# A change to a kernel

A Trainium2 kernel in raw Bass. Each change is traced through the code before it is run; then its result is given, and at the end why.

## The inputs

From the reference program:

~~~python
D_MODEL = 1024
BATCH = 1
SEQ = 256
DEPTH = 1
RW_HEAD_DIM = 64
RW_WIDTH = D_MODEL // 2
RW_HEADS = RW_WIDTH // RW_HEAD_DIM
RW_DECAY_RANK = 64
RW_ICLR_RANK = 64
RW_GATE_RANK = 128
RW_GN_EPS = 64e-5
RET_QK_DIM = 64
RET_QK_WIDTH = D_MODEL // 2
RET_HEADS = RET_QK_WIDTH // RET_QK_DIM
RET_V_DIM = 2 * RET_QK_DIM
RET_V_WIDTH = RET_HEADS * RET_V_DIM
RET_CHUNK = 128
ROPE_BASE = 10000.0
RET_GN_EPS = 1e-5
D_FF = 2816
CONV_WIDTH = 3
RMS_EPS = 1e-6
RW_SIZES = (RW_WIDTH, RW_WIDTH, RW_WIDTH, RW_DECAY_RANK, RW_ICLR_RANK, RW_GATE_RANK)
RET_SIZES = (RET_QK_WIDTH, RET_QK_WIDTH, RET_V_WIDTH, RET_V_WIDTH)
RW_COLS = sum(RW_SIZES)
RET_COLS = sum(RET_SIZES)
IN_SIZES = (RW_COLS, RET_COLS, D_MODEL, D_MODEL)
IN_COLS = sum(IN_SIZES)
DEPTH_2 = 2
N_A_LAYERS = DEPTH_2 // 2
N_B_LAYERS = DEPTH_2 - N_A_LAYERS
SSM_EXPAND = 2
D_INNER = SSM_EXPAND * D_MODEL
SSM_HEAD_DIM = 64
SSM_HEADS = D_INNER // SSM_HEAD_DIM
SSM_GROUPS = 4
SSM_HPG = SSM_HEADS // SSM_GROUPS
def setup_inputs(seed=0):
    out = dict(first_inputs(seed))
    for name, value in second_inputs(seed + 1).items():
        if name != "x":
            out[name + "_2"] = value
    return out
def setup_inputs(seed=0):
    import zlib
    import numpy as np
    out = dict(_drawn_inputs(seed))
    spreads = {}
    factors = {'rw_w2': 8.0,
     'rw_lnx_b': 8.0,
     'ffn_conv_b': 6.115,
     'ssm_conv_b_2': 3.968,
     'kv_norm_w_2': 8.0,
     'k_norm_w_2': 8.0,
     'attn_norm_w_2': 8.0,
     'q_norm_w_2': 8.0,
     'attn_sinks_2': 34.393,
     'ple_norm_w_2': 8.0}
    for name, (base, spread) in spreads.items():
        noise = np.random.default_rng([zlib.crc32(name.encode()), seed]).standard_normal(out[name].shape)
        drawn = base * np.exp(spread * noise) if base else spread * noise
        out[name] = jnp.asarray(drawn.astype(out[name].dtype))
    for name, factor in factors.items():
        out[name] = (out[name] * factor).astype(out[name].dtype)
    return out
~~~

## The kernel

This version passes the check below. Parts that the changes do not touch are left out, as marked.

~~~python
from contextlib import ExitStack
import numpy as np
import concourse.bass as bass
from concourse import mybir
F32 = mybir.dt.float32
F32R = mybir.dt.float32r
I32 = mybir.dt.int32
ALU = mybir.AluOpType
ACT = mybir.ActivationFunctionType
AX = mybir.AxisListType
P = 128
D = 1024
KT = D // P
T = 256
# ... lines 15 to 32 left out
    before = np.where(col > row, 0.0, NEG)
# ... lines 34 to 46 left out
def weight_units():
    out = []
    def turned(name, w, c0, cols, first=0):
        for j in range(first, cols // 256):
            out.append((f"{name}{j}", w, 0, KT, c0 + 256 * j, 256))
# ... lines 52 to 54 left out
    def deep(name, w, n):
        for t in range(0, n, 2):
            out.append((f"{name}{t // 2}", w, t * P, 2, 0, D))
    for j in RW:
        out.append((f"rw{j}", "w_in", 0, KT, 256 * j, 256))
    for n, name in enumerate(["q", "k", "v0", "v1", "g0", "g1", "s0", "s1", "s2", "s3"]):
        rows("r" + name, "w_in", 1792 + 512 * n)
    deep("brw", "w_branch_rw", 4)
    deep("bret", "w_branch_ret", 8)
    deep("wo", "w_out", 8)
    for j in range(11):
        for part, c0 in (("g", 0), ("v", 2816)):
            out.append((f"up{j}{part}", "ffn_w_up", 0, KT, c0 + 256 * j, 256))
    deep("dn", "ffn_w_down", 22)
    turned("xbc", "ssm_in_w_2", 2048, 1536)
    out.append(("dt", "ssm_in_w_2", 0, KT, 5120, 32))
# ... lines 71 to 74 left out
    def embed(m):
        out.append((f"pp{m}", f"ple_proj_w_2:{m}", 0, 2, 0, D))
# ... lines 77 to 93 left out
QUARTERS.update({"R": 2, ("scores", 0): 4, ("scores", 1): 4, "o": 6, "yT": 6, "end": 8})
# ... lines 95 to 115 left out
def build(nc, io, out, where, ncols):
    ctx = ExitStack()
    with ctx:
# ... lines 119 to 121 left out
        def sem(name):
            if name not in sems:
                sems[name] = ctx.enter_context(nc.semaphore(name))
            return sems[name]
# ... lines 126 to 134 left out
        postw = sb("postw", [P, D])
        rowp = sb("rowp", [P, 64 + 64 + 16 + 32 * 3])
        h = sb("h", [P, 2, D])
        xT = (sb("xT_upper", [P, KT, T], F32R), sb("xT_lower", [P, KT, T], F32R))
# ... lines 139 to 141 left out
        arena = sb("arena", [P, ARENA])
# ... lines 143 to 148 left out
        def ar(at, *shape, of=arena):
            n = int(np.prod(shape))
            v = of[:, at:at + n]
            if len(shape) == 2:
                v = v.rearrange("p (a b) -> p a b", a=shape[0])
            if len(shape) == 3:
                v = v.rearrange("p (a b c) -> p a b c", a=shape[0], b=shape[1])
            if len(shape) == 4:
                v = v.rearrange("p (a b c d) -> p a b c d", a=shape[0], b=shape[1], c=shape[2])
            return v
# ... lines 159 to 166 left out
        def two(at, at2, *shape):
            return ar(at, *shape, of=split_arena), ar(at2, *shape, of=split_arena)
        hs = ar(0, 2, D)
# ... lines 170 to 176 left out
        vrow, yrow = ar(17424, 2, 512), ar(5648, 2, 512)
# ... lines 178 to 181 left out
        ex, ex2, ex3 = ar(18960, 4, 256), ar(19984, 4, 256), ar(21008, 4, 256)
        lor = ar(22032, 2, 256)
        inv, invT, t1, lk = ar(23056, 8, P), ar(24080, 8, P), ar(25104, 8, P), ar(11280, 8, P)
        mid = ar(25616, 8)
        yrw = ar(16400, 4, T)
        yrwT = two(15376, 12304, 4, T)
        vr, gr = h, ar(2048, 2, D)
        sg = ar(21520, 2, 2, D)
        qT, kTr = ar(6672, 4, T), ar(7696, 4, T)
        sT = ar(25104, 8, P)
        rst = ar(11280, 4, T)
        orow = ar(13328, 2, D)
        oT = two(2048, 4096, KT, T)
        ro = lora
        mrow, mT = ar(13328, 2, D), two(9232, 11280, KT, T)
        mtmp = ar(17424, 512)
        actT = two(2048, 7680, 22, T)
        acc = ar(13312, 2, 4, T)
        zrow = ar(2048, 2, 2048)
        xbc = ar(6144, 24, T)
        cbm = postw[:, :].rearrange("p (a b) -> p a b", a=2)
        xs = ar(12288, 2, 2048)
        cacc = ar(22528, 4, T)
        xd = ar(16384, 2, 2048)
        xdd = ar(20480, 2048)
        wT = ar(22528, 2, 8, P)
        eT2 = ar(24576, 2, 512)
        bR = ar(25600, 512)
        ss0 = ar(0, 4, 512)
        ygT = [two(6144 + 2048 * b, 7168 + 2048 * b, 4, T) for b in range(2)]
        prow, pT = ar(2048, 2, T), two(2560, 3072, 2, T)
        psg = ar(3584, 2, 512)
        xT2 = two(20480, 22528, KT, T)
        kvr = ar(4096, 2, 512)
        aq, ag = ar(5120, 2, D), ar(7168, 2, D)
        at1, at2 = ar(9216, 2, D), ar(11264, 2, D)
        aqr = ar(13312, 2, D)
        aqT = ar(15360, 2, 4, T)
        akT = ar(17408, 2, T)
        akr = ar(17920, 2, T)
        asb = ar(18432, 2, 512)
        aeT = ar(20480, 2, 512)
        ao = ar(21504, 2, D)
        aoT = two(9216, 11264, KT, T)
        ssq, rstd = sm(0, 4), sm(4, 4)
        mean, var, rs8 = sm(8, 2, 32), sm(72, 2, 32), sm(136, 2, 32)
# ... lines 228 to 276 left out
        def tiles(ap, n):
# ... lines 278 to 298 left out
        def emptied(eng, *keys):
            for key in keys:
                bank, n = use_of[key]
                eng.wait_ge(psum_emptied[bank], n)
# ... lines 303 to 311 left out
        def _(pe):
            mm = pe.matmul
            def turns(key, bank, ins):
                ps = take(pe, key, bank)
                for j, a in enumerate(ins):
                    m, n = a.shape
                    last = pe.transpose(ps[0:n, j * P:j * P + m], a, ident[0:m, 0:m])
                fill(last, key)
            def norm_turns(n):
                for i in range(2):
                    pe.wait_ge(sem("rows_scaled"), 2 * n + i + 1)
                    for q in range(2):
                        turns(("nT", n, i, q), (0 if n in (3, 5) else 4) + 2 * i + q, [hs[:, i, P * (4 * q + j):P * (4 * q + j + 1)]
# ... lines 325 to 329 left out
            def unit(name):
                n = index[name]
                pe.wait_ge(lowers, n + 1)
                return tiles(part(upper, PARTS, n), n), tiles(part(lower, LOADS, n), n)
# ... lines 334 to 342 left out
            every = slice(None)
            def turned(name, keys, banks, norm=None):
                w = unit(name)
                for c in range(2):
                    ps = take(pe, keys[c], banks[c])
                    for k in range(KT):
                        if norm is not None and c == 0 and k % 4 == 0:
                            xT_ready(norm, 2 + k // 2)
                        last = mm3(ps[:, 0:T], both(w, every, k, slice(c * P, c * P + P)), both(xT, every, k, every),
                                   k == 0, k == KT - 1)
                    fill(last, keys[c])
                used(name, key=keys[1])
            def deep_product(name, n, xt, key, banks, before={}):
                ps = {(i, f): take(pe, (key, i, f), banks + 2 * i + f) for i in range(2) for f in range(2)}
                for t in range(n):
                    if t in before:
                        before[t]()
                    if t % 2 == 0:
                        w = unit(f"{name}{t // 2}")
                    for i in range(2):
                        for f in range(2):
                            last = mm3(ps[i, f][:, :], both(xt, every, t, slice(i * P, i * P + P)),
                                       both(w, every, t % 2, slice(512 * f, 512 * f + 512)), t == 0, t == n - 1)
                            if t == n - 1:
                                fill(last, (key, i, f))
                    if t == n - 1:
                        used(f"{name}{t // 2}", key=(key, 1, 1))
                    elif t % 2:
                        used(f"{name}{t // 2}", last)
# ... lines 372 to 396 left out
            def dense(place):
                for m in range(*quarters[place]):
                    name, (half, r) = DENSE[m // 8], divmod(m % 8, 4)
                    i, kk = divmod(r, 2)
                    key = lambda t: (name, t)
                    if half == kk == 0:
                        dense_banks[i] = take(pe, key(i), 6 + i)
                    w = unit(f"{name}.{half}")
                    for k in (2 * kk, 2 * kk + 1):
                        last = mm3(dense_banks[i][:, :], both(xT, every, 4 * half + k, slice(i * P, i * P + P)),
                                   both(w, every, k, every), half + k == 0, half == 1 and k == 3)
                    if half and kk:
                        fill(last, key(i))
                    if i and kk:
                        used(f"{name}.{half}", *((last,) if half == 0 else (None, key(1))))
# ... lines 412 to 414 left out
            for m, j in enumerate(RW):
# ... lines 416 to 441 left out
                if m == 5:
                    pe.wait_ge(sem("knorm_wide"), 1)
                    for q in range(2):
                        ps = take(pe, ("kn", q), 4 + q)
                        for e in range(2):
                            p = 2 * q + e
                            for i in range(2):
                                last = mm(ps[:, T * e + P * i:T * e + P * i + P],
# ... lines 450 to 453 left out
            for q in range(2):
                ps = take(pe, ("bs", q), 4 + q)
                for e in range(2):
                    last = mm(ps[:, T * e:T * e + T], const("blk"), ex2[:, 2 * q + e, :], start=True, stop=True)
# ... lines 458 to 460 left out
            for i in range(2):
                turns(("vT", i), 2 + i, [pr[:, 8 + p, 1 + P * i:1 + P * i + P] for p in range(4)])
            dense("decayed")
            pe.wait_ge(sem("decayed"), 1)
            for n in range(2):
                if n == 0:
                    turns(("kbT", 0), 2, [kt[:, p, 0, :] for p in range(4)])
                    turns(("kbT", 1), 3, [bt[:, p, 0, :] for p in range(4)])
                for hd in range(8):
                    p, o = hd // 2, hd % 2
                    r = slice(64 * o, 64 * o + 64)
# ... lines 472 to 474 left out
                for o in range(2):
                    r = slice(64 * o, 64 * o + 64)
# ... lines 477 to 504 left out
                if n:
                    pe.wait_ge(sem("qk_rope"), 2)
                    for i in range(2):
                        turns(("qT", i), 2 * i, [qr[:, i, P * p:P * p + P] for p in range(4)])
                    for i in range(2):
                        turns(("kTr", i), 2 * i + 1, [kr[:, i, P * p:P * p + P] for p in range(4)])
# ... lines 511 to 532 left out
                for p in range(4):
                    if n:
                        mm(ps[:, P * p:P * p + P], zr[:, p, n, P:2 * P], s0[:, p, :], start=True, stop=False)
                    for o in range(2):
                        hd = 2 * p + o
                        c = slice(64 * hd, 64 * hd + 64)
# ... lines 539 to 541 left out
                if n == 0:
                    emptied(pe, ("kbT", 0), ("kbT", 1))
                    ps = take(pe, ("st",), 5)
                    for p in range(4):
                        c = slice(P * p, P * p + P)
# ... lines 547 to 550 left out
            def scores_of(n):
                for o in range(2):
                    r = slice(64 * o, 64 * o + 64)
# ... lines 554 to 578 left out
                    last = mm(ps[:, 256 * e:256 * e + 256], kr[:, 0, P * p:P * p + P], vr[:, 0, 256 * p:256 * p + 256],
                              start=True, stop=True)
                fill(last, ("R", g))
            dense("R")
            emptied(pe, ("qT", 0), ("qT", 1), ("kTr", 0), ("kTr", 1))
            scores_of(0)
            dense(("scores", 0))
            outputs_of(0)
            scores_of(1)
# ... lines 588 to 606 stand in the diff
            for i in range(2):
                for q in range(2):
                    turns(("mT", i, q), 4 + 2 * i + q, [mrow[:, i, P * (4 * q + j):P * (4 * q + j) + P] for j in range(4)])
            emptied(pe, *[("mT", i, q) for i in range(2) for q in range(2)])
            deep_product("wo", 8, mT, "wo", 0)
            norm_turns(1)
            for j in range(11):
                for v, name in enumerate("gv"):
                    b = 4 * (j % 2) + 2 * v
# ... lines 616 to 618 left out
            deep_product("dn", 22, actT, "dn", 0)
            norm_turns(2)
            def x_turns(q):
                pe.wait_ge(sem("xbc_ready"), 4 * q + 4)
                for i in range(2):
                    turns(("xsT", i, q), 4 + 2 * (q % 2) + i, [xbc[:, 4 * q + j, P * i:P * i + P] for j in range(4)])
            for j in range(12):
# ... lines 626 to 629 left out
                if j == 5:
                    ps = take(pe, ("dt",), 4)
                    w = unit("dt")
                    for i in range(2):
                        for k in range(KT):
                            last = mm3(ps[:, 32 * i:32 * i + 32], both(xT, every, k, slice(i * P, i * P + P)),
                                       both(w, every, k, every), k == 0, k == KT - 1)
# ... lines 637 to 646 left out
            def z_piece(j, half, i):
# ... lines 648 to 650 left out
                for k in range(4):
                    last = mm3(z_banks[j][i][:, :], both(xT, every, 4 * half + k, slice(i * P, i * P + P)),
# ... lines 653 to 660 left out
            def spread(z):
                g, n, hf = STEPS[z]
                ps = take(pe, ("bc", z), 4 + z % 2)
                mm(ps[:, :].rearrange("p (a b) -> p a b", a=4), masks[:, 0, :],
                   masks[:, 1, :].unsqueeze(1).broadcast_to([P, 4, P]), start=True, stop=False)
# ... lines 666 to 669 left out
                fill(last, ("bc", z))
# ... lines 671 to 682 left out
            def group_turns(g, i):
                pe.wait_ge(sem("yg_rows"), 2 * g + i + 1)
                turns(("gT", g, i), 7, [xs[:, i, 512 * g + P * j:512 * g + P * j + P] for j in range(4)])
            out_banks = {}
            def out_tile(t):
# ... lines 688 to 693 left out
                for i in range(2):
                    pe.wait_ge(sem("ygT_ready"), 2 * g + i + 1)
                    for f in range(2):
                        last = mm3(out_banks[i, f][:, :], both(ygT[g % 2], every, t % 4, slice(i * P, i * P + P)),
                                   both(w, every, t % 2, slice(512 * f, 512 * f + 512)), t == 0, t == 15)
# ... lines 699 to 707 left out
            turns(("bR",), 5, [xbc[:, 16 + g, 0:P] for g in range(4)])
# ... lines 709 to 751 left out
            def embedding_turns(m):
                pe.wait_ge(sem("p_landed"), 16 * (m + 1))
                turns(("pT", m), 7, [prow[:, i, P * k:P * k + P] for k in range(2) for i in range(2)])
# ... lines 755 to 917 left out
        def _(act):
            chain = [0]
            def link(ins):
                chain[0] += 1
                ins.then_inc(sem("act_chain"), 1)
                act.wait_ge(sem("act_chain"), chain[0])
# ... lines 924 to 935 left out
                    .then_inc(sem("operand_uppers"), 1)
# ... lines 937 to 946 left out
            def norm(n):
                for i in range(2):
# ... lines 949 to 955 left out
                    A(rstd[:, i:i + 1], ssq[:, i:i + 1], ACT.Sqrt, scale=1.0 / D, bias=eps6).then_inc(sem("root"), 1)
            def post_norm(key, count):
# ... lines 958 to 962 left out
                act.wait_ge(sem("post_sum"), count)
                A(rstd[:, 0:2], ssq[:, 0:2], ACT.Sqrt, scale=1.0 / D, bias=eps6).then_inc(sem("root2"), 1)
# ... lines 965 to 968 left out
            A(rstd[:, 3:4], eps6, ACT.Sqrt)
# ... lines 970 to 974 left out
            def dense(place):
                before, after = quarters[place]
                until = max(before, after - 3)
                for m in range(dense_at[0] + 1, until + 1):
                    name, r = DENSE[(m - 1) // 8], (m - 1) % 8 + 1
                    if r in (6, 8):
                        dense_out(name, 0 if r == 6 else 1)
                    if r in (4, 8):
                        split_to(f"{name}.{r // 4 - 1}", 2)
                dense_at[0] = max(dense_at[0], until)
            def dense_out(name, i):
# ... lines 986 to 990 left out
                elif name[1] == "g":
                    f = int(name[2])
                    copy(gr[:, i, 512 * f:512 * f + 512], (name, i), func=ACT.Silu)
# ... lines 994 to 997 left out
            for m, j in enumerate(RW):
                for c in (2 * j, 2 * j + 1):
                    ps = full(act, ("rw", c))
                    A(pr[:, c, 1:257], ps[:, 0:T], ACT.Identity, scale=keep[:, c:c + 1]).then_inc(sem("rw_kept"), 1)
# ... lines 1002 to 1006 left out
                if m == 2:
# ... lines 1008 to 1010 left out
                    for p in range(4):
                        ps = full(act, ("w", p))
                        empty(A(ld[:, p, :], ps[:, 0:T], ACT.Sigmoid, bias=pc("rw_w0", p)), ("w", p))
                        ps = full(act, ("a", p))
                        empty(A(av[:, p, :], ps[:, 0:T], ACT.Sigmoid, bias=pc("rw_a0", p)), ("a", p))
                if m == 3:
                    act.wait_ge(sem("knorm_in"), 1)
                    A(kroot[:, :, :], knorm[:, :, :], ACT.Sqrt).then_inc(sem("knorm_root"), 1)
                    for p in range(4):
                        copy(gT[:, p, :], ("g", p), T)
# ... lines 1021 to 1024 left out
                if m == 4:
                    act.wait_ge(sem("knorm_ready"), 1)
                    A(kwide.rearrange("p i (a b) -> p i a b", a=8), kroot.unsqueeze(3).broadcast_to([P, 2, 8, 64]), ACT.Copy) \
# ... lines 1028 to 1047 left out
            for n in range(2):
# ... lines 1049 to 1065 left out
                dense(("rhs", n))
                copy(sa[:], ("sa", n))
                dense(("sa", n))
                copy(yrow[:, n, :], ("y", n))
                dense(("y", n))
            dense("R")
            dense(("scores", 0))
            for n in range(2):
                for g in range(2):
# ... lines 1075 to 1095 stand in the diff
            split_to("bret3", 2)
            for i in range(2):
                for q in range(2):
                    upper_of(mT, ("mT", i, q), 4 * q, i)
            split_to("wo3", 1)
            post_norm("wo", 1)
            split_to("wo3", 2)
            norm(1)
            norm_upper(1)
# ... lines 1105 to 1108 left out
            for j in range(11):
                for c in range(4):
# ... lines 1111 to 1118 left out
                    A(acc[:, j % 2, c, :], ps[:, 0:T], ACT.Identity, bias=fcb(ch), scale=fcw(2, ch)) \
# ... lines 1120 to 1135 left out
            for c in range(24):
# ... lines 1137 to 1141 left out
                A(cacc[:, c % 4, :], ps[:, 0:T], ACT.Identity, bias=scb(c), scale=scw(3, c)).then_inc(sem("stap0"), 1)
# ... lines 1143 to 1171 left out
            def group_squares(g, i):
                act.wait_ge(sem("yz_ready"), 2 * g + i + 1)
                A(xd[:, i, 512 * g:512 * g + 512], xs[:, i, 512 * g:512 * g + 512], ACT.Square,
                  accum_out=mean[:, i, g:g + 1]).then_inc(sem("yg_sq"), 1)
            def group_root(g):
                act.wait_ge(sem("yg_sq"), 2 * g + 2)
                A(var[:, :, g], mean[:, :, g], ACT.Sqrt, scale=1.0 / 512, bias=eps6).then_inc(sem("yg_root"), 1)
# ... lines 1179 to 1186 left out
            for z, (g, n, hf) in enumerate(STEPS):
                ps = full(act, ("bc", z))
# ... lines 1189 to 1193 left out
                empty(ins, ("bc", z))
# ... lines 1195 to 1216 left out
                A(pT[0][:, :, :], ps[:, :].rearrange("p (a b) -> p a b", a=2), ACT.Copy).then_inc(sem("operand_uppers"), 1)
# ... lines 1218 to 1236 left out
            def head_rows(dst, sq, key, cols_):
                ps = full(act, key)
                A(sq, ps[:, 0:cols_], ACT.Square).then_inc(sem("hn_sq"), 1)
                empty(A(dst, ps[:, :], ACT.Copy), key)
            def head_root(count, m):
                act.wait_ge(sem("hn_in"), count)
                A(rs8[:, :, 0:m], var[:, :, 0:m], ACT.Sqrt).then_inc(sem("hn_root"), 1)
# ... lines 1244 to 1298 left out
        def _(ve):
            chain = [0]
            def link(ins):
                chain[0] += 1
                ins.then_inc(sem("ve_chain"), 1)
                ve.wait_ge(sem("ve_chain"), chain[0])
            TT, TS, STT = ve.tensor_tensor, ve.tensor_scalar, ve.scalar_tensor_tensor
            mul, add, sub, mx_ = ALU.mult, ALU.add, ALU.subtract, ALU.max
            def bc(a, *shape):
                return a.broadcast_to(list(shape))
# ... lines 1309 to 1320 left out
                ve.wait_ge(sem("operand_uppers"), lowered[0])
# ... lines 1322 to 1325 left out
            ve.nop().then_inc(sem("eps_set"), 1)
# ... lines 1327 to 1331 left out
            def norm(n, name, r0=0):
                for i in range(2):
                    ve.wait_ge(sem("root"), 2 * n + i + 1)
                    link(ve.reciprocal(rstd[:, i:i + 1], rstd[:, i:i + 1]))
                    TS(hs[:, i, :], h[:, i, :], rstd[:, i:i + 1], None, mul).then_inc(sem("rows_scaled"), 1)
# ... lines 1337 to 1364 left out
            def post_norm(key, n):
# ... lines 1366 to 1373 left out
                for i in range(2):
# ... lines 1375 to 1380 left out
                    TT(h[:, i, :], h[:, i, :], tmph[:, i, :], add).then_inc(sem("h_ready"), 1)
# ... lines 1382 to 1386 left out
            ve.nop().then_inc(sem("keep_ready"), 1)
# ... lines 1388 to 1390 left out
            def dense(place):
                before, after = quarters[place]
                until = max(before, after - 3)
                for m in range(dense_at[0] + 1, until + 1):
                    name, r = DENSE[(m - 1) // 8], (m - 1) % 8 + 1
                    if r in (4, 8):
                        split_to(f"{name}.{r // 4 - 1}", 2)
                dense_at[0] = max(dense_at[0], until)
            def angles():
# ... lines 1400 to 1413 left out
                link(TS(cosd[:, :, 32:64], angn[:, :, :], float(np.pi), -two_pi, ALU.is_gt, mul))
                link(TT(angn[:, :, :], angn[:, :, :], cosd[:, :, 32:64], add))
                TS(angn[:, :, :], angn[:, :, :], 3.1415925, -3.1415925, ALU.min, mx_).then_inc(sem("angles"), 1)
            def angle_rows():
                ve.wait_ge(sem("trig"), 2)
                link(ve.tensor_copy(cosd[:, :, 32:64], cosd[:, :, 0:32]))
                link(TS(sind[:, :, 0:32], sind[:, :, 32:64], -1.0, None, mul))
            for m, j in enumerate(RW):
                for c in ((13, 12) if m == 0 else (2 * j, 2 * j + 1)):
                    ps = full(ve, ("rw", c))
                    ve.wait_ge(sem("rw_kept"), 2 * m + 2)
                    ins = STT(out=pr[:, c, 2:257], in0=ps[:, 0:T - 1], scalar=pc("rw_mu", c), in1=pr[:, c, 2:257],
                              op0=mul, op1=add)
                    ins.then_inc(sem("shifted"), 1)
                for c in (2 * j, 2 * j + 1):
                    ve.wait_ge(sem("shifted"), 2 * m + 2)
                    empty(ve.nop(), ("rw", c))
# ... lines 1431 to 1436 left out
                if m == 3:
                    ps = full(ve, ("ss",))
                    empty(TS(knorm[:, :, :], ps[:, 0:16].rearrange("p (a b) -> p a b", a=2), 1e-24, None, mx_), ("ss",))
                    emptied(ve, ("ss",))
                    ve.nop().then_inc(sem("knorm_in"), 1)
                    emptied(ve, ("w", 0), ("w", 1), ("w", 2), ("w", 3))
                    for p in range(4):
                        for n in range(2):
                            c = slice(P * n, P * n + P)
                            ins = ve.tensor_tensor_scan(cc[:, p, c], bc(const("ones")[:, 0:1], P, P), ld[:, p, c], 0.0,
                                                        mul, add)
                            ins.then_inc(sem("scan"), 1)
                    ve.wait_ge(sem("knorm_root"), 1)
                    ve.reciprocal(kroot[:, :, :], kroot[:, :, :]).then_inc(sem("knorm_ready"), 1)
# ... lines 1451 to 1454 left out
                    link(TT(c4, c4, bc(mid.unsqueeze(2), P, 8, P), sub))
                    link(TT(ld[:, :, :], cc[:, :, :], ld[:, :, :], sub))
                    ve.nop().then_inc(sem("cum_ready"), 1)
                    TT(fcol[:, :], fcol[:, :], cc[:, :, 127], add).then_inc(sem("fcol_in"), 1)
                if m == 5:
                    for p in range(4):
                        ps = full(ve, ("kn", p // 2))
                        e = T * (p % 2)
                        ins = STT(out=kn[:, p, :], in0=k_[:, p, :], scalar=pc("rw_k_k", p), in1=ps[:, e:e + T],
# ... lines 1464 to 1485 left out
            for p in range(4):
                ps = full(ve, ("bs", p // 2))
                e = T * (p % 2)
                ins = TT(v_[:, p, :], v_[:, p, :], ps[:, e:e + T], mul)
# ... lines 1490 to 1495 left out
            def rope_tile(x, n, tab, t1_, t2_, dst):
                c = bc(cosd[:, tab, :].unsqueeze(1), P, n, 64)
                s1 = bc(sind[:, tab, 0:32].unsqueeze(1), P, n, 32)
                s2 = bc(sind[:, tab, 32:64].unsqueeze(1), P, n, 32)
# ... lines 1500 to 1502 left out
                link(TT(dst, t1_, t2_, add))
            def rope_piece(z):
# ... lines 1505 to 1510 left out
                ins = TT(v, v, bc(const(g).unsqueeze(2), P, 8, 64), mul)
# ... lines 1512 to 1516 left out
            for n in range(2):
                for hd in range(8):
# ... lines 1519 to 1521 left out
                    empty(TT(mats[:, hd, :, :].rearrange("p (a b) c -> p a (b c)", a=2),
                             ps[:, :].rearrange("p (a b) -> p a b", a=2), bc(both_masks.unsqueeze(1), P, 2, 2 * P), mul),
                          ("m", n, hd))
                emptied(ve, *[("m", n, hd) for hd in range(8)])
                ve.nop().then_inc(sem("mats_ready"), 8)
                iv = inv.rearrange("p (a o) c -> p a o c", o=2)
                for o in range(2):
                    ps = full(ve, ("L", n, o))
                    empty(TT(iv[:, :, o, :], four(ps), bc(const("off0L").unsqueeze(1), P, 4, P), mul), ("L", n, o))
                TT(invT[:, :, :], mats[:, :, 0, :], bc(const("off0").unsqueeze(1), P, 8, P), mul).then_inc(sem("inv_masked"), 1)
                emptied(ve, ("L", n, 0), ("L", n, 1))
                ve.wait_ge(sem("inv_masked"), n + 1)
                TT(inv[:, :, :], inv[:, :, :], bc(ident.unsqueeze(1), P, 8, P), add).then_inc(sem("inv_halves"), 1)
                ve.wait_ge(sem("inv_halves"), n + 1)
                TT(invT[:, :, :], invT[:, :, :], bc(ident.unsqueeze(1), P, 8, P), add).then_inc(sem("inv_start"), 1)
                dense(("L", n))
                ve.wait_ge(sem("inv_start"), n + 1)
                for k in range(1, LEVELS):
                    for q in range(2):
                        for key, dst in ((("x", n, k, q), inv), (("xt", n, k, q), invT)):
# ... lines 1542 to 1546 left out
                            empty(TT(d, d, four(ps), add), key)
# ... lines 1548 to 1559 left out
                if n == 0:
                    ps = full(ve, ("st",))
                    empty(TT(s0[:, :, :], four(ps), bc(const("blk").unsqueeze(1), P, 4, P), mul), ("st",))
                    emptied(ve, ("st",))
                    ve.wait_ge(sem("f_done"), 1)
                    for p in range(4):
                        ins = TS(s0[:, p, :], s0[:, p, :], fcol[:, p:p + 1], None, mul)
                        ins.then_inc(sem("s0c"), 1)
                    ve.wait_ge(sem("s0c"), 4)
# ... lines 1569 to 1598 stand in the diff
                    s1 = bc(sind[:, tab + i, 0:32].unsqueeze(1), P, n, 32)
                    s2 = bc(sind[:, tab + i, 32:64].unsqueeze(1), P, n, 32)
                    TT(t1_[:, i, :, :], x[:, i, :, :], c, mul)
                    TT(t2_[:, i, :, 0:32], x[:, i, :, 32:64], s1, mul)
                    link(TT(t2_[:, i, :, 32:64], x[:, i, :, 0:32], s2, mul))
            def rope(x, n, tab, t1_, t2_, dst):
                rope_products(x, n, tab, t1_, t2_)
                for i in range(2):
                    link(TT(dst[:, i, :, :], t1_[:, i, :, :], t2_[:, i, :, :], add))
            for g in range(2):
                ps = full(ve, ("R", g))
                empty(TT(rst[:, 2 * g:2 * g + 2, :], four(ps, 2), bc(const("blkret").unsqueeze(1), P, 2, 256), mul),
                      ("R", g))
            dense("R")
            for n in range(2):
                for o in range(2):
                    ps = full(ve, ("s", n, o))
                    if n:
                        full(ve, ("o", 0, 0))
                        full(ve, ("o", 0, 1))
                    for p in range(4):
                        hd = 2 * p + o
                        ins = STT(out=sT[:, hd, :], in0=ps[:, P * p:P * p + P], scalar=float(GAMMA[hd] ** -128.0),
                                  in1=incl, op0=mul, op1=mul)
# ... lines 1623 to 1635 stand in the diff
                    ins = TS(yrw[:, p, P * i:P * i + P], ps[:, P * p:P * p + P], pc("rw_lnx_w", p), pc("rw_lnx_b", p),
                             mul, add)
                empty(ins, ("yT", i))
# ... lines 1639 to 1656 stand in the diff
                    split_to(f"{name}.{r // 4 - 1}", 2)
            for f in range(4):
                for i in range(2):
                    emptied(ve, (f"rs{f}", i))
            for i in range(2):
                for q in range(2):
                    lower_of(oT, ("oT", i, q), 4 * q, i)
            split_to("bret3", 2)
            for i in range(2):
                for f in range(2):
                    c = slice(512 * f, 512 * f + 512)
                    ps = full(ve, ("brw", i, f))
                    empty(TT(mrow[:, i, c], ps[:, :], sg[:, i, 0, c], mul), ("brw", i, f))
            emptied(ve, *[("brw", i, f) for i in range(2) for f in range(2)])
            for i in range(2):
                for f in range(2):
                    c = slice(512 * f, 512 * f + 512)
                    ps = full(ve, ("bret", i, f))
                    empty(TT(mtmp, ps[:, :], sg[:, i, 1, c], mul), ("bret", i, f))
                    emptied(ve, ("bret", i, f))
                    link(TT(mrow[:, i, c], mrow[:, i, c], mtmp, add))
            ve.nop().then_inc(sem("merged"), 1)
# ... lines 1679 to 1685 left out
            def act_lower(j):
                for c in range(2):
                    ve.wait_ge(sem("actT_upper"), 2 * j + c + 1)
                    TT(actT[1][:, 2 * j + c, :], acc[:, j % 2, c, :], actT[0][:, 2 * j + c, :].bitcast(F32), sub) \
                        .then_inc(sem("act_ready"), 1)
            for j in range(11):
                b = j % 2
                for c in range(4):
# ... lines 1694 to 1700 left out
                    for tap in (1, 0):
                        sft = 2 - tap
                        a = acc[:, b, c, sft:T]
                        ins = STT(out=a, in0=ps[:, 0:T - sft], scalar=fcw(tap, ch), in1=a, op0=mul, op1=add)
# ... lines 1705 to 1717 left out
            TS(masks[:, 1, :], const("incl"), 1.0, 2.0 ** 100, sub, mul).then_inc(sem("mask_parts"), 1)
            ve.wait_ge(sem("mask_parts"), 2)
            ve.nop().then_inc(sem("masks_ready"), 1)
            def step_sizes():
# ... lines 1722 to 1724 left out
                empty(TT(dtv[:, :, :], d2, bc(dtb.unsqueeze(1), P, 2, 32), add), ("dt",))
                emptied(ve, ("dt",))
                link(TS(acs[:, :, :], dtv[:, :, :], -1.0, None, mul))
                TT(adt[:, :, :], dtv[:, :, :], acs[:, :, :], ALU.min).then_inc(sem("dt_in"), 1)
                link(TS(dtv[:, :, :], dtv[:, :, :], 0.0, None, mx_))
            def step_logs():
                ve.wait_ge(sem("dt_log"), 1)
                link(TT(dtv[:, :, :], dtv[:, :, :], adt[:, :, :], add))
                link(TS(arow, arow, -1.0, None, mul))
                TT(adt[:, :, :], dtv[:, :, :], bc(arow.unsqueeze(1), P, 2, 32), mul).then_inc(sem("adt_ready"), 1)
            def step_sums():
# ... lines 1736 to 1738 left out
                link(TS(nacs[:, :, :], v, -1.0, None, mul))
                empty(TT(tot, ps[:, 64:96], acs[:, 0, :], sub), ("ac",))
                emptied(ve, ("ac",))
                ve.nop().then_inc(sem("dte_in"), 1)
            for c in range(24):
# ... lines 1744 to 1747 left out
                for sft in (1, 2, 3):
                    a = cacc[:, c % 4, sft:T]
                    ins = STT(out=a, in0=ps[:, 0:T - sft], scalar=scw(3 - sft, c), in1=a, op0=mul, op1=add)
# ... lines 1751 to 1761 left out
            def step_rows(i):
                emptied(ve, *[("xsT", i, q) for q in range(4)])
                TT(hv(xd[:, i, :]), hv(xs[:, i, :]), bc(dtv[:, i, :].unsqueeze(2), P, 32, 64), mul) \
                    .then_inc(sem("xd_ready"), 1)
            def skip_rows(i):
                TT(hv(xs[:, i, :]), hv(xs[:, i, :]), bc(dsk_.unsqueeze(2), P, 32, 64), mul).then_inc(sem("skipped"), 1)
# ... lines 1768 to 1770 left out
            TT(hv(xdd[:]), hv(xd[:, 0, :]), bc(dte.unsqueeze(2), P, 32, 64), mul).then_inc(sem("xd_ready"), 1)
# ... lines 1772 to 1783 left out
            def weigh(z):
                g, n, hf = STEPS[z]
                emptied(ve, ("bc", z))
                if g:
                    full(ve, ("yd", g - 1, n))
                TT(wT[:, n, 4 * hf:4 * hf + 4, :], eT2[:, z % 2, :].rearrange("p (a b) -> p a b", a=4),
                   bc(cbm[:, n, P * g:P * g + P].unsqueeze(1), P, 4, P), mul).then_inc(sem("wT_ready"), 1)
            def gated(g, i):
                c = slice(512 * g, 512 * g + 512)
                emptied(ve, ("z", g, i))
                TT(xs[:, i, c], xs[:, i, c], zrow[:, i, c], mul).then_inc(sem("yz_ready"), 1)
            def join_diagonal(g, n):
                c = slice(512 * g, 512 * g + 512)
                ps = full(ve, ("yd", g, n))
                empty(TT(xs[:, n, c], xs[:, n, c], ps[:, :], add), ("yd", g, n))
                emptied(ve, ("yd", g, n))
            def scale_carried(g):
                e8 = lambda a: a.rearrange("p (a b) -> p a b", a=8)
                ps = full(ve, ("yo", g))
                empty(TT(e8(xdd[:, 512 * g:512 * g + 512]), e8(ps[:, :]),
                         bc(eac[:, 8 * g:8 * g + 8].unsqueeze(2), P, 8, 64), mul), ("yo", g))
            def join_carried(g):
                c = slice(512 * g, 512 * g + 512)
                emptied(ve, ("yo", g))
                link(TT(xs[:, 1, c], xs[:, 1, c], xdd[:, c], add))
            def group_scale(g):
                ve.wait_ge(sem("yg_root"), g + 1)
                link(ve.reciprocal(var[:, :, g], var[:, :, g]))
                for i in range(2):
                    c = slice(512 * g, 512 * g + 512)
                    TS(xs[:, i, c], xs[:, i, c], var[:, i, g:g + 1], None, mul).then_inc(sem("yg_rows"), 1)
            def group_lower(g, i):
# ... lines 1816 to 1824 left out
                ve.nop().then_inc(sem("ygT_ready"), 1)
# ... lines 1826 to 1853 left out
                ve.wait_ge(sem("operand_uppers"), lowered[0])
# ... lines 1855 to 1859 left out
            def plain_join(key):
                for i in range(2):
# ... lines 1862 to 1866 left out
                    ve.nop().then_inc(sem("h_ready"), 1)
            def embed(m):
# ... lines 1869 to 1871 left out
                for f in range(2):
                    split_to(f"pg{m}{f}.1", 2 - f)
                    for i in range(2):
# ... lines 1875 to 1880 left out
                        ve.nop().then_inc(sem("ple_used"), 1)
                        TT(h[:, i, c], h[:, i, c], tmph[:, i, c], add).then_inc(sem("out_ready") if m else sem("ple_joined"), 1)
                        if m == 0 and f:
                            ve.wait_ge(sem("ple_joined"), z + 1)
                            ve.nop().then_inc(sem("h_ready"), 1)
# ... lines 1886 to 1889 left out
            def norm_sums(n, sq, count, scale):
                ve.wait_ge(sem("hn_sq"), 2 * count)
                for i in range(2):
                    link(ve.tensor_reduce(var[:, i, 0:n], sq[:, i, :, :], AX.X, add))
                TS(var[:, :, 0:n], var[:, :, 0:n], scale / 64, scale * 1e-6, mul, add).then_inc(sem("hn_in"), 1)
            def norm_apply(x, n, w, count):
                ve.wait_ge(sem("hn_root"), count)
# ... lines 1897 to 1921 left out
            ve.nop().then_inc(sem("ak_rows"), 1)
# ... lines 1923 to 1931 left out
            def softmax_in(z):
# ... lines 1933 to 1945 left out
                TT(dsk[:, z % 2, 0:nh], sinks[:, hd:hd + nh], m, add).then_inc(sem("sub_ready"), 1)
            def softmax_out(z):
# ... lines 1948 to 1955 left out
                rows_ = ao[:, n, 64 * hd:64 * hd + 64 * nh]
# ... lines 1957 to 1960 left out
                TT(rows_, rows_, ag[:, n, 64 * hd:64 * hd + 64 * nh], mul).then_inc(sem("ao_rows"), 1)
# ... lines 1962 to 1998 left out
~~~

## The check

Each version is built for the chip and then run in the instruction-level simulator with its race detector on. The run must end, and the outputs must be finite and agree with the reference within bounds. A version can fail by a data race, a semaphore race, a deadlock, NaN or inf, wrong values, a read of memory that it has not written, or a refusal by the build. The simulator fills memory that was never written with NaN and refuses most reads of bytes that still belong to an earlier tile.

## Change 1, to the kernel above

~~~diff
--- before.py
+++ after.py
@@ -588,19 +588,19 @@
             dense(("scores", 1))
             outputs_of(1)
             dense("o")
-            pe.wait_ge(sem("y_rows"), 1)
+            pe.wait_ge(sem("y_rows"), 2)
             for i in range(2):
                 turns(("yT", i), 2 + i, [yrow[:, i, P * p:P * p + P] for p in range(4)])
             dense("yT")
             dense("end")
-            def o_turns():
-                pe.wait_ge(sem("o_rows"), 1)
-                for i in range(2):
-                    for q in range(2):
-                        turns(("oT", i, q), 4 + 2 * i + q,
-                              [orow[:, i, P * (4 * q + j):P * (4 * q + j) + P] for j in range(4)])
+            def o_turns(i):
+                pe.wait_ge(sem("o_rows"), i + 1)
+                for q in range(2):
+                    turns(("oT", i, q), 4 + 2 * i + q,
+                          [orow[:, i, P * (4 * q + j):P * (4 * q + j) + P] for j in range(4)])
             pe.wait_ge(sem("yrwT_ready"), 1)
-            deep_product("brw", 4, yrwT, "brw", 0, {2: o_turns})
+            o_turns(0)
+            deep_product("brw", 4, yrwT, "brw", 0, {3: lambda: o_turns(1)})
             emptied(pe, *[("oT", i, q) for i in range(2) for q in range(2)])
             deep_product("bret", 8, oT, "bret", 4)
             pe.wait_ge(sem("merged"), 1)
@@ -1075,21 +1075,23 @@
                     copy(orow[:, n, 512 * g:512 * g + 512], ("o", n, g))
                 if n == 0:
                     dense(("scores", 1))
+            def norm_root(count, i, m):
+                act.wait_ge(sem("gn_var"), count)
+                A(rs8[:, i:m, 0:8], var[:, i:m, 0:8], ACT.Sqrt).then_inc(sem("gn_root"), 1)
             dense("o")
-            act.wait_ge(sem("gn_var"), 1)
-            A(rs8[:, :, 0:8], var[:, :, 0:8], ACT.Sqrt).then_inc(sem("gn_root"), 1)
+            norm_root(1, 0, 2)
             dense("yT")
-            dense("end")
+            norm_root(2, 0, 1)
             act.wait_ge(sem("yrw_ready"), 1)
             A(yrwT[0][:, :, :], yrw[:, :, :], ACT.Copy).then_inc(sem("yrwT_upper"), 1)
+            dense("end")
+            norm_root(3, 1, 2)
             for m in range(dense_at[0] + 1, 81):
                 name, r = DENSE[(m - 1) // 8], (m - 1) % 8 + 1
                 if r in (6, 8):
                     dense_out(name, 0 if r == 6 else 1)
                 if r in (4, 8):
                     split_to(f"{name}.{r // 4 - 1}", 2)
-            act.wait_ge(sem("gn_var"), 2)
-            A(rs8[:, :, 0:8], var[:, :, 0:8], ACT.Sqrt).then_inc(sem("gn_root"), 1)
             for i in range(2):
                 for q in range(2):
                     upper_of(oT, ("oT", i, q), 4 * q, i)
@@ -1569,30 +1571,26 @@
                     ve.nop().then_inc(sem("state_ready"), 1)
                 dense(("sa", n))
                 dense(("y", n))
-            pumps = []
-            def pump():
-                if pumps:
-                    dense(pumps.pop(0))
-            def centre(rows_, n, w, eps, sqbuf, count):
-                x = rows_[:, :, 0:n * w].rearrange("p i (a b) -> p i a b", a=n)
-                sq = sqbuf[:, :, 0:n * w].rearrange("p i (a b) -> p i a b", a=n)
-                for i in range(2):
+            def centre(x, sq, tiles, n, w, eps, count):
+                for i in tiles:
                     ins = ve.tensor_reduce(mean[:, i, 0:n], x[:, i, :, :], AX.X, add)
                 link(ins)
-                link(TS(mean[:, :, 0:n], mean[:, :, 0:n], 1.0 / w, None, mul))
-                pump()
-                for i in range(2):
-                    link(TT(x[:, i, :, :], x[:, i, :, :], bc(mean[:, i, 0:n].unsqueeze(2), P, n, w), sub))
-                pump()
-                for i in range(2):
-                    link(TT(sq[:, i, :, :], x[:, i, :, :], x[:, i, :, :], mul))
-                pump()
-                for i in range(2):
-                    link(ve.tensor_reduce(var[:, i, 0:n], sq[:, i, :, :], AX.X, add))
-                TS(var[:, :, 0:n], var[:, :, 0:n], 1.0 / w, eps, mul, add).then_inc(sem("gn_var"), 1)
+                both_ = slice(tiles[0], tiles[-1] + 1)
+                link(TS(mean[:, both_, 0:n], mean[:, both_, 0:n], 1.0 / w, None, mul))
+                for i in tiles:
+                    ins = TT(x[:, i, :, :], x[:, i, :, :], bc(mean[:, i, 0:n].unsqueeze(2), P, n, w), sub)
+                link(ins)
+                for i in tiles:
+                    ins = TT(sq[:, i, :, :], x[:, i, :, :], x[:, i, :, :], mul)
+                link(ins)
+                for i in tiles:
+                    ins = ve.tensor_reduce(var[:, i, 0:n], sq[:, i, :, :], AX.X, add)
+                link(ins)
+                TS(var[:, both_, 0:n], var[:, both_, 0:n], 1.0 / w, eps, mul, add).then_inc(sem("gn_var"), 1)
                 ve.wait_ge(sem("gn_root"), count)
-                link(ve.reciprocal(rs8[:, :, 0:n], rs8[:, :, 0:n]))
-                return x
+                link(ve.reciprocal(rs8[:, both_, 0:n], rs8[:, both_, 0:n]))
+            def by_head(a, w):
+                return a[:, :, 0:8 * w].rearrange("p i (a b) -> p i a b", a=8)
             def rope_products(x, n, tab, t1_, t2_):
                 for i in range(2):
                     c = bc(cosd[:, tab + i, :].unsqueeze(1), P, n, 64)
@@ -1623,13 +1621,21 @@
                     empty(ins, ("s", n, o))
                 dense(("scores", n))
             emptied(ve, ("y", 0), ("y", 1))
-            x = centre(yrow, 8, 64, 64e-5, ar(19472, 2, 512), 1)
+            x = by_head(yrow, 64)
+            centre(x, by_head(ar(19472, 2, 512), 64), (0, 1), 8, 64, 64e-5, 1)
             for i in range(2):
-                ins = TT(x[:, i, :, :], x[:, i, :, :], bc(rs8[:, i, 0:8].unsqueeze(2), P, 8, 64), mul)
-                ins.then_inc(sem("yn"), 1)
-            ve.wait_ge(sem("yn"), 2)
-            ve.nop().then_inc(sem("y_rows"), 1)
+                TT(x[:, i, :, :], x[:, i, :, :], bc(rs8[:, i, 0:8].unsqueeze(2), P, 8, 64), mul).then_inc(sem("y_rows"), 1)
             dense("o")
+            def output_norm(i):
+                emptied(ve, ("o", i, 0), ("o", i, 1))
+                x = by_head(orow, P)
+                centre(x, by_head(ar(19472, 2, D), P), (i,), 8, P, 1e-5, 2 + i)
+                link(TT(x[:, i, :, :], x[:, i, :, :], bc(rs8[:, i, 0:8].unsqueeze(2), P, 8, P), mul))
+                for f in range(2):
+                    emptied(ve, (f"rg{f}", i))
+                TT(orow[:, i, :], orow[:, i, :], gr[:, i, :], mul).then_inc(sem("o_rows"), 1)
+            output_norm(0)
+            dense("yT")
             for i in range(2):
                 ps = full(ve, ("yT", i))
                 for p in range(4):
@@ -1639,18 +1645,10 @@
             emptied(ve, ("yT", 0), ("yT", 1))
             link(TT(yrw[:, :, :], yrw[:, :, :], v_, add))
             TT(yrw[:, :, :], yrw[:, :, :], gT[:, :, :], mul).then_inc(sem("yrw_ready"), 1)
-            dense("yT")
+            dense("end")
             ve.wait_ge(sem("yrwT_upper"), 1)
             TT(yrwT[1][:, :, :], yrw[:, :, :], yrwT[0][:, :, :].bitcast(F32), sub).then_inc(sem("yrwT_ready"), 1)
-            emptied(ve, ("o", 1, 0), ("o", 1, 1), ("o", 0, 0), ("o", 0, 1))
-            pumps += ["end"]
-            x = centre(orow, 8, P, 1e-5, ar(19472, 2, D), 2)
-            for i in range(2):
-                link(TT(x[:, i, :, :], x[:, i, :, :], bc(rs8[:, i, 0:8].unsqueeze(2), P, 8, P), mul))
-            for f in range(2):
-                for i in range(2):
-                    emptied(ve, (f"rg{f}", i))
-            TT(orow[:, :, :], orow[:, :, :], gr[:, :, :], mul).then_inc(sem("o_rows"), 1)
+            output_norm(1)
             for m in range(dense_at[0] + 1, 81):
                 name, r = DENSE[(m - 1) // 8], (m - 1) % 8 + 1
                 if r in (4, 8):
~~~

### Trace

1. The hunks, in order.
 - PE: the `y_rows` wait goes from 1 to 2. `o_turns` becomes per row tile `i`, waiting `o_rows` ≥ i+1. `o_turns(0)` (banks 4, 5) moves ahead of `deep_product("brw", ...)`; `o_turns(1)` (banks 6, 7) runs before t = 3.
 - ACT: three roots replace two: `norm_root(1, 0, 2)`, `(2, 0, 1)`, `(3, 1, 2)`. The `yrwT[0]` copy moves ahead of `dense("end")`.
 - Vector: `centre` takes a tile list and loses `pumps`.
 - Vector: `y_rows` is raised once per tile, and `yn` disappears. `output_norm(i)` runs per tile, with tile 0 before `dense("yT")`.
 - Vector: `dense("yT")` now precedes the yT evacuation, and `dense("end")` precedes the wait on `yrwT_upper`. `output_norm(1)` follows `yrwT_ready`; `o_rows` rises once per tile.

2. Semaphore totals. `y_rows` gets two increments, one from each `TT(...)` in the y loop, against a PE wait of 2. `gn_var` gets 1 (y), 2 (tile 0), 3 (tile 1), and `norm_root` waits for 1, 2, 3. The `centre` calls wait for `gn_root` counts 1, 2 and 2+1 = 3, and ACT raises it three times. `o_rows` reaches 2, and its waits are 1 and 2. Every threshold is met by exactly one history of increments.

3. Does dropping `yn` lose an ordering? The removed wait made both y multiplies complete before `y_rows`. Each multiply now raises `y_rows` itself, and PE needs both, so `yrow` is whole before `turns(("yT", i), ...)`.

4. Shapes in `centre`. For tiles (0, 1), `both_` is slice(0, 2); for (0,) it is slice(0, 1); for (1,) it is slice(1, 2). `norm_root(3, 1, 2)` writes `rs8[:, 1:2, 0:8]`, which is what `rs8[:, both_, 0:n]` reads. `by_head(orow, P)` views 8·128 = 1024 columns. The scratch `ar(19472, 2, D)` ends at 21520, where `sg` begins. All operands are fp32 in SBUF.
 Within each loop only the last instruction is linked. The two iterations touch different tiles, and the Trainium skill's PSUM text calls that queue strict FIFO. The linked later instruction completes after the earlier one's stream, so the tile-0 result is not the tail being read by the next pass.

5. Can tile 0's root deadlock? Vector waits there for `gn_root` ≥ 2 before its own `dense("yT")`, while ACT reaches `norm_root(2, 0, 1)` only after its `dense("yT")`. If the printed counts end at 80, the boundaries are R 52, scores 56 and 60, o 66, yT 72, end 80. ACT's `until` for yT is max(66, 69) = 69.
 ACT therefore handles 64 to 69: `dense_out` at 64 (PE piece index 63, in PE's `dense("o")`) and `split_to` at 64 and 68. The last plausibly waits for the unit whose use ends at PE index 67. Vector's `dense("o")` runs to 63 and at 60 has called `split_to` with lookahead 2, covering the unit of indices 64 to 67. PE index 66 needs bank 7, emptied by ACT at 64. No cycle appears; the body of `split_to` is left out.

6. ACT then waits `yrw_ready`. Vector produces it after `output_norm(0)`, `dense("yT")` to 69 and the two yT tiles. PE turned yT before its own `dense("yT")`, so this proceeds. ACT then writes `yrwT[0]`, and `dense("end")` to 77 follows. By the end of Vector's `dense("yT")` the lowers for indices 68 to 75 are split, the range which ACT's 70 to 77 needs from PE. `norm_root(3, 1, 2)` then meets Vector's `output_norm(1)`. No cycle here either.

7. PSUM banks for the moved turns. `o_turns(0)` takes 4 and 5, and `brw` takes 0 to 3. `o_turns(1)` takes 6 and 7, whose last dense users ACT empties at 78 and 80, after `norm_root(3, 1, 2)` and before its oT reads. At t = 3 the unit from t = 2 is still held in `w`. This closes.

8. Where do the oT results go? `oT = two(2048, 4096, KT, T)`, so the upper half occupies 2048 to 4096 of `split_arena`. `gr = ar(2048, 2, D)` occupies 2048 to 4096 of `arena`. The offsets are one layout: `rst` ends at 12304, `yrwT` lower is 12304 to 13328, `orow` 13328 to 15376, `yrwT` upper 15376 to 16400, `yrw` from there. The lines defining `split_arena` are left out, but this interlocking fits one set of bytes. Does anything keep `gr` intact until its last read?

9. The last read of `gr` is in `output_norm(1)`: `TT(orow[:, i, :], orow[:, i, :], gr[:, i, :], mul).then_inc(sem("o_rows"), 1)`, reading 3072 to 4096. Formerly one `o_rows` increment followed the read of all of `gr`, and every oT turn waited for it. That wait protected `gr` through PE's fill and ACT's `upper_of`.

10. Follow tile 0 now. PE passes `yrwT_ready` ≥ 1, raised before `output_norm(1)` starts, and `o_rows` ≥ 1. It fills ("oT", 0, 0) and ("oT", 0, 1). ACT, after `norm_root(3, 1, 2)` and pieces 78 to 80, runs `upper_of(oT, ("oT", i, q), 4 * q, i)`.
 For i = 0, q = 1 the arguments select k-tiles 4 to 7, columns 0 to 127: 2048 + 256·4 = 3072 to 3200, then 3328, 3584, 3840. These lie in `gr[:, 1, :]`.

11. Is there an ordering edge from the `gr[:, 1]` read to that write? ACT's third root waits `gn_var` ≥ 3, which Vector raises before its reciprocal, its scaling TT and the `gr` TT. Pieces 78 to 80 depend on PE's dense products, whose last lowers come from Vector's `dense("yT")`, earlier still. The fills for i = 0 depend only on `o_rows` ≥ 1. Vector's lower for "brw1" precedes the `gr` read, and PE needs it only at t = 2, after `o_turns(0)`. No printed wait on ACT requires `o_rows` ≥ 2 before the tile-0 write. For q = 0 the bytes 2048 to 3072 are `gr[:, 0]`, whose read raised `o_rows` to 1, so that half is ordered.

12. Other overlaps: oT lower, 4096 to 6144, covers part of `yrow`, but PE's `yT` turns were emptied earlier and Vector writes the lower after both output norms. `yrwT[0]` at 15376 is clear of `orow`. Neither adds a fault.

13. Forecast: the counts and engine order appear to terminate, so no hang is expected first. The fault is ACT's write of tile 0's upper oT over `gr[:, 1, :]` while Vector's final gate multiply may still have to read it. The split `o_rows` removed the only ordering. A race detector should report this unordered pair before any value comparison.

Verdict before the run: it fails with a data race (chance of passing: 7 in 100).

### Result

The version failed with a data race.

~~~text
RaceCondition: Single-core race (core 0)
READ(arena) without proper synchronization with prior op WRITE(split_arena_51) which is Activation instruction #151, but this READ is only synchronized with Activation instructions through #146.
Prior Instruction I-6720 : ACT Activation wait:S[psum_full5]>=28 out=[dt.float32r@split_arena_51_set+3072:[[26128, 128], [256, 4], [1, 128]]] in=[dt.float32@bank5_set:[[512, 128], [1, 512]], 0, 1, 0] func=ActivationFunctionType.Copy  update:S[operand_uppers]++1
Current Instruction I-8513 : DVE TensorTensor wait:S[psum_emptied7]>=10 out=[dt.float32@arena_set+14352:[[26128, 128], [1, 1024]]] in=[dt.float32@arena_set+14352:[[26128, 128], [1, 1024]], dt.float32@arena_set+3072:[[26128, 128], [1, 1024]]] op=AluOpType.mult  update:S[o_rows]++1
~~~

## Trying a fix

Steps 9 to 11 found it: I-6720 is ACT's `upper_of` write at split_arena+3072, I-8513 Vector's tile-1 `gr` multiply reading arena+3072, raising `o_rows` only afterwards. ACT must wait for `o_rows` 2 before its oT copies; the PE turns can stay split.

~~~diff
--- before.py
+++ after.py
@@ -1093,4 +1093,5 @@
                 if r in (4, 8):
                     split_to(f"{name}.{r // 4 - 1}", 2)
+            act.wait_ge(sem("o_rows"), 2)
             for i in range(2):
                 for q in range(2):
~~~

ACT now writes oT only after both `gr` reads. The wait follows `norm_root(3, 1, 2)` and all pieces to 80, so Vector already has what `output_norm(1)` needs from ACT, and no cycle appears. `o_rows` ends at exactly 2. Tile 0's squares reuse the bytes of the y squares, 19472 to 20496. The remaining risk is a second fault after the oT copies or in left-out helpers. Chance of passing: 88 in 100.

The patched version passed the check.

The run confirms that the printed wait ends the reported race and closes no cycle in the simulator; the patched version was not run on a chip. It cures the fault but orders slightly more than needed: the tile-0 copy for q = 0 overwrites gates already read. It gives up overlapping that one copy with the tile-1 gate multiply. A wait just before the copy for i = 0, q = 1 would spare it (not run).

## Why change 1 failed

The upper half of `oT` and the gates `gr` are the same bytes, so a write of `oT` needs an order after the last read of whatever gates it covers. The layout splits them differently: `gr` is divided by row tile, `oT` by k-tile, so tile 0's k-tiles 4 to 7 lie over tile 1's gates. Before the change the one `o_rows` increment, raised by the multiply over both tiles, held back each PE turn and so each ACT copy. The skill's architecture page says that engines run in parallel and synchronize only through semaphores, so a chip could multiply by overwritten gates (not run).

The trace in hindsight. Steps 9 to 11 decided it, on the shared layout that step 8 inferred from offsets and that the message bears out.

One phrase in step 11 is false: "The fills for i = 0 depend only on `o_rows` ≥ 1". PE also passes `pe.wait_ge(sem("yrwT_ready"), 1)` and `take` first, as step 10 partly says. Neither orders the gate read.

Steps 5 and 6 assumed the end count 80 and what `split_to` covers; step 11's place for "brw1" rests on that too. The patched version's pass settles, for the simulator, that the per-tile semaphores and the reordered `dense` calls end, with the added ACT wait in place.

To carry over. When one semaphore increment for a whole buffer is split per tile, check each consumer's writes: if tile 0's output overlies an operand still to be read for tile 1, the old single increment was also protecting that read.
